# A change to a kernel

A Trainium2 kernel in raw Bass. Each change is traced through the code before it is run; then its result is given, and at the end why.

## The inputs

From the reference program:

~~~python
D_MODEL = 1024
BATCH = 1
SEQ = 1024
DEPTH = 1
DEC_BATCH = 8
DEC_SEQ = 1
PAST_LEN = 2048
PAGE_SIZE = 128
HEAD_DIM = 64
NSA_HEADS = 8
NSA_GROUPS = 2
HPG = NSA_HEADS // NSA_GROUPS
ROT_DIM = HEAD_DIM // 4
ROPE_THETA = 500000.0
CMP_BLK = 32
CMP_STRIDE = 16
CMP_HID = HEAD_DIM
SLC_BLK = 64
N_SEL = 16
WINDOW = 512
Q_BLK = 128
HG_HEADS = 4
HG_FDIM = 128
HG_IDIM = 128
HG_CHUNK = 64
D_FF = 2816
CONV_W = 3
EPS = 1e-6
NEG = -1e30
NSA_WIDTH = NSA_HEADS * HEAD_DIM
KV_WIDTH = NSA_GROUPS * HEAD_DIM
HG_FWIDTH = HG_HEADS * HG_FDIM
HG_IWIDTH = HG_HEADS * HG_IDIM
IN_SPLITS = (NSA_WIDTH, KV_WIDTH, KV_WIDTH, KV_WIDTH, KV_WIDTH, KV_WIDTH, KV_WIDTH, 3 * NSA_HEADS,
             HG_FWIDTH, HG_FWIDTH, HG_IWIDTH, HG_IWIDTH, D_MODEL, D_MODEL)
N_IN = sum(IN_SPLITS)
kernel_name = 'nsa_hgrn2_gated_hybrid_step'
~~~

The reference program's inputs, by name, type and shape:

~~~text
x_prompt: float32 [1, 1024, 1024]
x_sample: float32 [8, 1, 1024]
cache_cmp_k: float32 [1, 160, 128, 2, 64]
cache_cmp_v: float32 [1, 160, 128, 2, 64]
cache_slc_k: float32 [1, 160, 128, 2, 64]
cache_slc_v: float32 [1, 160, 128, 2, 64]
cache_win_k: float32 [1, 8, 512, 2, 64]
cache_win_v: float32 [1, 8, 512, 2, 64]
state_hgrn: float32 [1, 8, 4, 128, 128]
state_ffn_conv: float32 [1, 8, 2, 2816]
page_table: int32 [8, 16]
c_prompt: float32 [1, 1024]
c_sample: float32 [8, 1024]
ada_w: float32 [1, 1024, 6144]
ada_b: float32 [1, 6144]
norm_attn: float32 [1, 1024]
norm_ffn: float32 [1, 1024]
w_in: float32 [1, 1024, 5400]
q_gain: float32 [1, 64]
k_gain: float32 [1, 3, 64]
cmp_w1: float32 [1, 2, 2048, 64]
cmp_w2: float32 [1, 2, 64, 64]
cmp_pe: float32 [1, 2, 32, 64]
hg_lb: float32 [2, 512]
hg_norm: float32 [1, 128]
w_br_nsa: float32 [1, 512, 1024]
w_br_hg: float32 [1, 512, 1024]
w_out: float32 [1, 1024, 1024]
w_up: float32 [1, 1024, 5632]
conv_w: float32 [1, 3, 2816]
conv_b: float32 [1, 2816]
w_down: float32 [1, 2816, 1024]
~~~

## The kernel

This version passes the check below. Parts that the changes do not touch are left out, as marked.

~~~python
import math
import numpy as np
import concourse.bass as bass
import concourse.mybir as mybir
F32 = mybir.dt.float32
F32R = mybir.dt.float32r
BF16 = mybir.dt.bfloat16
I32 = mybir.dt.int32
U32 = mybir.dt.uint32
U8 = mybir.dt.uint8
ALU = mybir.AluOpType
ACT = mybir.ActivationFunctionType
AX = mybir.AxisListType
P = 128
D = 1024
KT = D // P
SEQ = 1024
NB = 8
TOK = SEQ + NB
TT = SEQ // P
CH = TOK // 3
# ... lines 22 to 38 left out
HGH = 4
DFF = 2816
FT = DFF // P
# ... lines 42 to 52 left out
        self.kind, self.t, self.h, self.lo, self.n, self.last = kind, t, h, lo, n, last
# ... lines 54 to 57 left out
        self.sem, self.base, self.n, self.per = sem, 0, 0, None
    def link(self, eng, ins):
        self.n += 1
        ins.then_inc(self.sem, 1)
        eng.wait_ge(self.sem, self.base + self.n)
    def enter(self, i, per):
        self.before = self.base + self.n
# ... lines 65 to 106 left out
def allocate(nc):
# ... lines 108 to 119 left out
    x, x_short = region("xT", KT * TOK)
    s.xT, s.xT_r = view(x, 0, KT, TOK), x_short(0, KT, TOK)
    s.hT = sb("hT", [P, KT, TOK], F32R)
    s.ring, s.ring_short = region("ring", 8192)
# ... lines 124 to 130 left out
    s.vec = sb("vec", [P, 80], F32)
    s.conv = sb("conv", [P, 4, FT], F32)
# ... lines 133 to 138 left out
    s.psall = nc.alloc_psum_tensor("psall", [P, 8 * 512], F32)
    s.ps = [s.psall[:, 512 * i:512 * (i + 1)] for i in range(8)]
    s.stage_sems = []
    def sem(name):
        s.stage_sems.append(nc.alloc_semaphore(name))
        return s.stage_sems[-1]
    s.sem = sem
# ... lines 146 to 148 left out
    s.oN = view(s.work, 0, 4, TOK)
    s.oH = view(s.work, 4128, 4, TOK)
    s.qT = view(s.work, 8256, 4, TOK)
    s.ksT = view(s.work, 12384, TOK)
    s.kwT = view(s.work, 13416, TOK)
# ... lines 154 to 166 left out
def view(t, start, *shape):
    n = 1
    for x in shape:
        n *= x
    v = t[:, start:start + n]
    if len(shape) == 1:
        return v
    names = "abcd"[:len(shape)]
    return v.rearrange(f"p ({' '.join(names)}) -> p {' '.join(names)}", **dict(zip(names, shape)))
def bc(ap, shape):
    return ap.to_broadcast(list(shape))
def high(eng, hi, src):
    return eng.tensor_copy(hi, src)
def low(eng, lo, src, hi):
    return eng.tensor_tensor(lo, src, hi, ALU.subtract)
def product(pe, out, w, x, first, last):
    pe.matmul(out, w[0], x[0], start=first, stop=False)
    pe.matmul(out, w[0], x[1], start=False, stop=False)
    return pe.matmul(out, w[1], x[0], start=False, stop=last)
class Norm:
    def __init__(self, s, name, A, shift, t, lo, sq, logs, rstd, part, banks):
        self.s, self.A, self.shift, self.t, self.lo = s, A, shift, t, lo
        self.sq, self.logs, self.rstd, self.part, self.banks = sq, logs, rstd, part, banks
        self.squared, self.summed, self.rstd_ready = (s.sem(f"{name}_{x}") for x in ("squared", "summed", "rstd"))
# ... lines 191 to 194 left out
    def sum(self, pe, k):
        pe.wait_ge(self.squared, k + 1)
        for c in range(3):
            last = pe.matmul(self.s.ps[self.banks[c]][:, 0:CH], self.s.ones[:, :], self.sq[k % 2][:, c * CH:(c + 1) * CH],
                             start=(k == 0), stop=(k == KT - 1))
        last.then_inc(self.summed, 1)
    def root(self, act):
        s = self.s
        act.wait_ge(self.summed, KT)
        for c in range(3):
            last = act.activation(self.logs[:, c * CH:(c + 1) * CH], s.ps[self.banks[c]][:, 0:CH], ACT.Ln,
                                  bias=s.eps[:, 0:1], scale=1.0 / D)
        s.act_chain.link(act, last)
        act.activation(self.rstd, self.logs, ACT.Exp, scale=-0.5).then_inc(self.rstd_ready, 1)
        act.wait_ge(self.rstd_ready, 1)
# ... lines 210 to 215 left out
    def scale_and_take_low(self, v):
        s, ch, t = self.s, self.s.dve_chain, self.t
        dec = slice(SEQ, TOK)
        part = self.part
        ch.link(v, v.tensor_tensor(part, s.xT[:, :, dec], self.A[:, :, 1:NB + 1], ALU.mult))
        ch.link(v, v.tensor_tensor(part, part, bc(self.rstd[:, dec].unsqueeze(1), (P, KT, NB)), ALU.mult))
        ch.link(v, v.tensor_tensor(t[:, :, dec], part, s.mod[:, self.shift:self.shift + KT, 1:NB + 1], ALU.add))
        ch.link(v, high(v, s.hT[:, :, dec], t[:, :, dec]))
        ch.link(v, low(v, self.lo[:, :, dec], t[:, :, dec], s.hT[:, :, dec]))
# ... lines 225 to 228 left out
        for k in range(KT):
            v.scalar_tensor_tensor(out=t[:, k, 0:SEQ], in0=s.xT[:, k, 0:SEQ], scalar=self.A[:, k, 0:1],
                                   in1=self.rstd[:, 0:SEQ], op0=ALU.mult, op1=ALU.mult).then_inc(self.scaled, 1)
# ... lines 232 to 234 left out
def stage_modulation(nc, s, T, norm, projections):
    x_tm = view(s.work, 0, TT + 1, D)
    rows = view(s.work, 9216, P)
    crow = view(s.work, 9344, P)
    c_tm = view(s.work, 9472, D)
    add_f = view(s.work, 10496, 2, P)
    panel = [view(s.ring, 2048 * i, KT, 256) for i in range(4)]
# ... lines 242 to 250 left out
    with nc.Block() as block:
# ... lines 252 to 267 left out
        def _(act):
# ... lines 269 to 279 left out
            act.dma_start(s.rope[0:NB, TT, :], T["c_rope"][SEQ:TOK]).then_inc(x_in, 16)
# ... lines 281 to 338 left out
        def _(v):
# ... lines 340 to 349 left out
            v.tensor_copy(s.vec[:, 0:73], s.ps[2][:, 0:73]).then_inc(evac_v, 1)
            v.tensor_copy(s.conv[:, :, :], view(s.ps[3], 0, 4, FT)).then_inc(evac_v, 1)
# ... lines 352 to 363 left out
def finish_modulation(s, v, first, end, ps):
    n = end - first
    s.dve_chain.link(v, v.tensor_tensor(s.mod[:, first:end, :], view(ps, 0, n, 9),
                                        bc(s.vec[:, first:end].unsqueeze(2), (P, n, 9)), ALU.add))
def scale_gain(s, v, A, scale, gain):
    ch = s.dve_chain
    ch.link(v, v.tensor_scalar(A[:, :, :], s.mod[:, scale:scale + KT, :], 1.0, None, ALU.add))
    ch.link(v, v.tensor_tensor(A[:, :, :], A[:, :, :], bc(s.vec[:, gain:gain + KT].unsqueeze(2), (P, KT, 9)), ALU.mult))
class TokenMajorWeights:
    def __init__(self, s, T):
        self.groups = ((C_Q, 512), (C_KC, 384), (C_VS, 408), (C_HI, 512))
        home, short = (s.work, s.ring), (s.work_short, s.ring_short)
# ... lines 376 to 383 left out
    def take_high(self, v, g):
        v.wait_ge(self.loaded[g], 16)
        high(v, self.hi[g], self.raw[g]).then_inc(self.cut, 1)
    def take_low(self, pool, g):
        pool.wait_ge(self.cut, g + 1)
        low(pool, self.lo[g], self.raw[g], self.hi[g]).then_inc(self.split, 1)
def stage_token_major(nc, s, T, weights, norm):
    groups, raw, w_hi, w_lo, w_loaded = weights.groups, weights.raw, weights.hi, weights.lo, weights.loaded
    cut, split = weights.cut, weights.split
# ... lines 393 to 402 left out
    squared, summed, rstd_ready = s.sem("t_squared"), s.sem("t_summed"), s.sem("t_rstd")
# ... lines 404 to 407 left out
    with nc.Block() as block:
        @block.gpsimd
        def _(pool):
            weights.take_low(pool, 1)
            for g in (2, 3):
                pool.wait_ge(mm, (g - 1) * NT)
                weights.load(pool, g)
                weights.take_low(pool, g)
        @block.sync
        def _(sp):
            weights.load(sp, 1)
# ... lines 419 to 447 left out
        def _(pe):
# ... lines 449 to 465 left out
            for u in range(UNITS):
# ... lines 467 to 473 left out
                if u == 0:
                    for k in range(KT):
                        pe.wait_ge(norm.ready, k + 1)
                        for first in range(n_psum):
                            cols = slice(first * P, (first + 1) * P)
                            last = product(pe, s.ps[first][:, 0:w], (s.hT[:, k, cols], s.xT_r[:, k, cols]),
# ... lines 480 to 486 left out
                for k in range(KT):
                    last = product(pe, s.ps[u % n_psum][0:n, 0:w], (s.hT[:, k, cols], s.xT_r[:, k, cols]),
# ... lines 489 to 492 left out
        def _(act):
# ... lines 494 to 506 left out
            for u in range(UNITS):
# ... lines 508 to 541 left out
                act.activation(st[0:n, 16:24], st[0:n, 8:16], ACT.Exp, scale=-0.5).then_inc(rstd_ready, 1)
        @block.vector
        def _(v):
# ... lines 545 to 550 left out
            weights.take_high(v, 1)
            for u in range(3 * NT):
                if u in (NT + 6, 2 * NT + 6):
                    v.wait_ge(mm, (u // NT) * NT)
                    weights.take_high(v, u // NT + 1)
# ... lines 556 to 571 left out
                v.wait_ge(rstd_ready, u + 1)
                shape = (n, kinds, heads, HD)
                rstd = st[0:n, 16:16 + kinds * heads].rearrange("p (k h) -> p k h", k=kinds).unsqueeze(3)
# ... lines 575 to 581 left out
                ch.link(v, v.tensor_tensor(dst, parts(ps, P if g == 2 else 0), bc(rstd, shape), ALU.mult))
                v.nop().then_inc(dve_free, 1)
                for kd in range(kinds):
                    row = s.gain[0:n, gain + (kd if g else 0), :].unsqueeze(1)
                    last = v.tensor_tensor(dst[:, kd], dst[:, kd], bc(row, (n, heads, HD)), ALU.mult)
                ch.link(v, last)
                for kd in range(kinds):
                    x = dst[:, kd, :, 0:16]
                    a, b = (r[0:n, kd * 128:kd * 128 + heads * 16].rearrange("p (h c) -> p h c", c=16) for r in rot)
                    v.tensor_tensor(a, x, bc(s.rope[0:n, t, 0:16].unsqueeze(1), (n, heads, 16)), ALU.mult)
                    ch.link(v, v.tensor_tensor(b, x, bc(s.rope[0:n, t, 16:32].unsqueeze(1), (n, heads, 16)), ALU.mult))
# ... lines 593 to 601 left out
def stage_compress(nc, s, T):
    rows = [view(s.ring, 2048 * a, CMP_STRIDE, P) for a in range(2)]
    pairs = [view(s.ring, 4096 + 2048 * a, NG, 8, P) for a in range(2)]
# ... lines 605 to 769 left out
def stage_prompt_attention(nc, s, T):
    prob = [view(s.ring, 1024 * i, 1024) for i in range(2)]
    probT = [view(s.ring, 2048 + 1024 * i, 1024) for i in range(2)]
    o_tm = [view(s.ring, 4096 + 512 * i, 512) for i in range(2)]
    part = view(s.ring, 5120, 512)
    top = view(s.ring, 5632, 2, 8)
    total = view(s.ring, 5648, 4, 8)
    coef = view(s.ring, 5680, 8)
    cmp_add = view(s.work, 23880, 256).bitcast(BF16).rearrange("p (t n) -> p t n", t=TT)
    cmp_add_f = view(s.ring, 6144, TT, HD)
    cmp_mul = view(s.ring, 6656, TT, HD)
    score = [s.psall[:, 1024 * i:1024 * (i + 1)] for i in range(2)]
# ... lines 782 to 819 left out
    with nc.Block() as block:
# ... lines 821 to 831 left out
        def _(pe):
            def scores(u):
                wait(pe, exped, u.i - 1)
                ps = score[u.i % 2]
                if u.kind == 0:
                    for g in range(NG):
                        pe.matmul(ps[:, 512 * g:512 * g + 256], s.identb[:, :],
                                  bc(cmp_add[:, u.t, :].unsqueeze(1), (P, HPG, HD)), start=True, stop=False)
# ... lines 840 to 864 left out
            for u, nxt in steps():
# ... lines 866 to 871 left out
                for c, c0, n in u.chunks:
                    wait(pe, moved[c % 2], done_chunks(c) - 1)
                    out = turn_ps[c % 2]
                    for k in range(n):
# ... lines 876 to 879 left out
                        else:
                            src = o_tm[u.t % 2] if u.kind == 3 else prob[u.i % 2]
# ... lines 882 to 937 left out
        def _(v):
            ch = s.dve_chain
            def maxima(u):
# ... lines 941 to 954 left out
                v.tensor_tensor(by_group(pr[:, 0:512]), heads, bc(most.unsqueeze(3), (P, NG, HPG, HD)),
# ... lines 956 to 958 left out
                ch.link(v, v.tensor_tensor(e, e, bc(cmp_mul[:, u.t, :].unsqueeze(1), (P, NH, HD)), ALU.mult))
# ... lines 960 to 962 left out
            def combine(u):
# ... lines 964 to 969 left out
                by = bc(coef.rearrange("p (g j) -> p g j", g=NG).unsqueeze(3), (P, NG, HPG, HD))
                if u.kind == 0:
# ... lines 972 to 974 left out
                    v.tensor_tensor(pairs(o_tm[u.t % 2]), src, by, ALU.mult).then_inc(combined, 1)
                else:
                    v.wait_ge(combined, u.branch)
                    ch.link(v, v.tensor_tensor(pairs(part), src, by, ALU.mult))
                    v.tensor_tensor(o_tm[u.t % 2], o_tm[u.t % 2], part, ALU.add).then_inc(combined, 1)
# ... lines 980 to 996 left out
def stage_decode_attention(nc, s, T):
    ROWS = NB * NH
    BUFS = 4
    buf = [view(s.ring, 2048 * i, 16, P) for i in range(BUFS)]
    of = [(b + 2) % BUFS for b in range(NB)]
    win_keys = [view(s.ring, 512 * b, 4, P) for b in range(NB)]
    win_vals = [view(s.ring, 4096 + 512 * b, 4, P) for b in range(NB)]
# ... lines 1004 to 1037 left out
    O = s.psall[0:NH, 6 * 512:8 * 512].rearrange("p (b c) -> p b c", c=P)
    with nc.Block() as block:
# ... lines 1040 to 1187 left out
        def _(act):
            ch = s.act_chain
            exps = [0]
            def exp_rows(weights, bias, total, new):
                exps[0] += 1
                act.wait_ge(v_to_a, exps[0])
                ch.link(act, act.activation(weights, weights, ACT.Exp, bias=bias, accum_out=total))
# ... lines 1195 to 1207 left out
        def _(v):
# ... lines 1209 to 1232 left out
            def compressed_weights():
# ... lines 1234 to 1237 left out
                ch.link(v, v.tensor_copy(grp_all[0:NC_S, :].rearrange("p (x j) -> p x j", j=HPG),
                                         bc(grp[0:NC_S, :].unsqueeze(2), (NC_S, NB * NG, HPG))))
# ... lines 1240 to 1246 left out
            def select():
# ... lines 1248 to 1250 left out
                mine, other = bc(imp.unsqueeze(2), (ROWS, NS_S, NS_S)), bc(imp.unsqueeze(1), (ROWS, NS_S, NS_S))
# ... lines 1252 to 1283 left out
            for g in range(NG):
                half = slice(g * HD, (g + 1) * HD)
                v.tensor_copy(qbd[half].rearrange("p (b g j) -> p b g j", g=NG, j=HPG)[:, :, g, :],
                              s.qT[half, :, SEQ:TOK].rearrange("p j b -> p b j"))
            v.tensor_copy(knew[:, 0, :], s.ksT[:, SEQ:TOK])
            ch.link(v, v.tensor_copy(knew[:, 1, :], s.kwT[:, SEQ:TOK]))
# ... lines 1290 to 1305 left out
            ch.link(v, v.tensor_tensor(blocks(rows), blocks(s.psall[0:ROWS, 0:2048]),
                                       bc(pen[:, 0:32].unsqueeze(1).unsqueeze(3), (ROWS, 16, 32, 4)), ALU.add))
# ... lines 1308 to 1316 left out
            for g in range(NG):
                half = slice(g * HD, (g + 1) * HD)
                last = v.tensor_copy(s.oN[half, :, SEQ:TOK].rearrange("p j b -> p b j"),
                                     s.ps[5][half, 0:ROWS].rearrange("p (b g j) -> p b g j", g=NG, j=HPG)[:, :, g, :])
            ch.link(v, last)
def stage_hgrn(nc, s, T, next_weights):
    kinds = (C_HQ, C_HF, C_HG)
    w_in = T["w_in"][0].rearrange("(k p) n -> p k n", p=P)
    raw = [view(s.ring, 2048 * i + 1024, KT, P) for i in range(2)]
    w_hi, w_lo = ([s.ring_short(2048 * i + at, KT, P) for i in range(2)] for at in (0, 1024))
    q, k, b, sg = ([view(s.work, 8256 + 4128 * par + 1032 * i, TOK) for par in range(2)] for i in range(4))
    E = view(s.ring, 4096, SEQ)
    state = view(s.ring, 5120, NB, P)
    vb = view(s.ring, 6144, NB, P)
    S = view(s.ring, 7168, TT, P)
# ... lines 1332 to 1334 left out
    o_tm = view(s.work, 21360 + 1024, TT, P)
# ... lines 1336 to 1338 left out
    dec, dec_d, ssq, rstd, lnv = (st[:, 24 + 8 * i:32 + 8 * i] for i in range(5))
    od, sqd, lnd, rstd_d, part = (st[:, 64 + 8 * i:72 + 8 * i] for i in range(5))
# ... lines 1341 to 1350 left out
    rstd_ready, o_ready, o_scaled, o_turned, o_read = (s.sem(f"g_{n}") for n in ("rstd", "o", "o_scaled", "o_turned", "o_read"))
# ... lines 1352 to 1355 left out
    with nc.Block() as block:
        @block.sync
        def _(sp):
            sp.dma_start(kdT.bitcast(I32), T["c_levels"]).then_inc(masks_in, 16)
            for h in range(HGH):
# ... lines 1361 to 1364 left out
            sp.wait_ge(projected, SLOTS * HGH)
            next_weights.load(sp, 0, 0)
        @block.gpsimd
        def _(pool):
# ... lines 1369 to 1373 left out
            def take_low(j):
                pool.wait_ge(cut, j + 1)
                low(pool, w_lo[j % 2], raw[j % 2], w_hi[j % 2]).then_inc(split, 1)
# ... lines 1377 to 1379 left out
            for r in range(HGH + 1):
                h = r - 1
                if r < HGH:
# ... lines 1383 to 1386 left out
                if r < HGH - 1:
# ... lines 1388 to 1391 left out
                if r < HGH - 1:
                    take_low(3 * r + 4)
                if 1 <= r < HGH:
                    load_states(r)
            pool.wait_ge(states_out, 32 * HGH)
        @block.tensor
        def _(pe):
            def project(r, u):
# ... lines 1400 to 1405 left out
                cols = slice(c * CH, (c + 1) * CH)
                for i in range(KT):
                    last = product(pe, s.ps[c][:, 0:CH], (w_hi[j % 2][:, i, :], w_lo[j % 2][:, i, :]),
                                   (s.hT[:, i, cols], s.xT_r[:, i, cols]), i == 0, i == KT - 1)
                last.then_inc(projected, 1)
            def attend(h, u):
# ... lines 1412 to 1442 left out
                if u == 8:
# ... lines 1444 to 1447 left out
                    for c in range(TT):
                        out = s.ps[6 + c // 4][:, (c % 4) * P:(c % 4 + 1) * P]
                        last = pe.matmul(out, AT[:, c, :], s.vhi[:, c, h * P:(h + 1) * P], start=True, stop=(c == 0))
                        if c:
                            last = pe.matmul(out, s.oH[:, h, c * P:(c + 1) * P], S[:, c - 1, :], start=False, stop=True)
                    last.then_inc(o_ready, 1)
            def turn_output(h):
                pe.wait_ge(o_scaled, h + 1)
                for c in range(TT):
                    last = pe.transpose(s.ps[6 + c // 4][:, (c % 4) * P:(c % 4 + 1) * P], o_tm[:, c, :], s.ident[:, :])
                last.then_inc(o_turned, 1)
            for r in range(HGH + 1):
# ... lines 1460 to 1466 stand in the diff
            turn_output(HGH - 1)
        @block.scalar
        def _(act):
            ch = s.act_chain
            func = (ACT.Copy, ACT.Sigmoid, ACT.Silu)
            def halves(u):
                m = 64 >> u
                return E[:, 0:SEQ].rearrange("p (b h m) -> p b h m", h=2, m=m)
            def evacuate(r, u):
                kind, c = u // 3, u % 3
                dst = (q, b, sg)[kind][r % 2]
                act.wait_ge(projected, SLOTS * r + u + 1)
                act.activation(dst[:, c * CH:(c + 1) * CH], s.ps[c][:, 0:CH], func[kind]).then_inc(evac, 1)
            def attend(h, u):
# ... lines 1481 to 1489 left out
                if u == 2:
                    act.wait_ge(kd_turned, h + 1)
                    act.activation(kdT.rearrange("p c n -> p (c n)"), s.psall[:, 6 * 512:8 * 512],
                                   ACT.Copy).then_inc(kd_copied, 1)
                    act.wait_ge(diff, JOBS * h + 5)
                    act.activation(dec_d, b[p][:, SEQ:TOK], ACT.Exp)
                    act.activation(E, b[p][:, 0:SEQ], ACT.Exp).then_inc(exped, 1)
                if u == 8:
                    act.wait_ge(dec_sum, h + 1)
                    ch.link(act, act.activation(lnd, s.ps[5][:, NB:2 * NB], ACT.Ln, bias=s.eps[:, 0:1], scale=1.0 / P))
                    act.activation(rstd_d, lnd, ACT.Exp, scale=-0.5).then_inc(rstd_ready, 1)
# ... lines 1501 to 1506 left out
                    act.activation(rstd, lnv, ACT.Exp, scale=-0.5).then_inc(rstd_ready, 1)
            act.wait_ge(lb_sub, 1)
            act.activation(st[:, 8:16], st[:, 8:16], ACT.Exp).then_inc(lb_exp, 1)
            for r in range(HGH + 1):
                for u in range(SLOTS):
                    if r >= 1:
                        attend(r - 1, u)
                    if r < HGH:
# ... lines 1515 to 1519 left out
        def _(v):
            ch = s.dve_chain
            rows = s.vec[:, 64:72].rearrange("p (a r) -> p a r", a=2)
            pair = st[:, 8:16].rearrange("p (a r) -> p a r", a=2)
            ch.link(v, v.tensor_tensor(most, rows[:, 0], rows[:, 1], ALU.max))
            v.tensor_tensor(pair, rows, bc(most.unsqueeze(1), (P, 2, 4)), ALU.subtract).then_inc(lb_sub, 1)
# ... lines 1526 to 1533 left out
            def cut_weights(j):
                v.wait_ge(w_loaded[j % 2], 16 * (j // 2 + 1))
                wait(v, projected, 3 * (j - 1))
                high(v, w_hi[j % 2], raw[j % 2]).then_inc(cut, 1)
            cut_weights(0)
            cut_weights(1)
            def forget(r, u):
                p = r % 2
                j = 3 * r + u // 3 + 1
                if u % 3 == 2 and 2 <= j < 3 * HGH:
# ... lines 1544 to 1554 left out
            def pick(h, u):
                for half in range(2):
                    v.wait_ge(level, 2 * (8 * h + u) + half + 1)
                    v.copy_predicated(AT[:, 4 * half:4 * half + 4, :], bc(masks[:, u, :].unsqueeze(1), (P, 4, P)),
                                      view(s.ps[3 + half], 0, 4, P)).then_inc(picked, 1)
            def attend(h, u):
                p = h % 2
                chunks = lambda x: x[:, 0:SEQ].rearrange("p (c n) -> p c n", n=P)
                if u < 7:
# ... lines 1564 to 1566 left out
                    v.tensor_tensor(blocks(E), blocks(b[p]), bc(blocks(b[p])[:, :, m - 1:m], (P, 512 // m, 2 * m)),
# ... lines 1568 to 1571 left out
                if u < 7:
                    if u == 2:
                        v.wait_ge(kd_turned, h + 1)
                    if u == 1:
                        wait(v, o_turned, h)
                    if u >= 2:
                        v.wait_ge(level, 2 * (8 * h + u - 2) + 2)
                    v.wait_ge(exped, JOBS * h + job[u] + 1)
                    v.tensor_tensor(halves(X[u % 2])[:, :, 0], halves(k[p])[:, :, 0], halves(E)[:, :, 0], ALU.mult)
                    ch.link(v, v.tensor_tensor(halves(X[u % 2])[:, :, 1], halves(q[p])[:, :, 1], halves(E)[:, :, 1],
# ... lines 1582 to 1587 stand in the diff
                                    ALU.subtract).then_inc(diff, 1)
                    v.wait_ge(exped, JOBS * h + 3)
                    v.wait_ge(level, 2 * 8 * h + 2)
                    ch.link(v, v.tensor_tensor(X[0], k[p][:, 0:SEQ], E[:, 0:SEQ], ALU.mult))
                    v.nop().then_inc(kd_ready, 1)
                if u == 2:
                    v.nop().then_inc(diff, 1)
                    v.wait_ge(exped, JOBS * h + 5)
                    v.tensor_copy(dec, chunks(E)[:, :, P - 1])
                    ch.link(v, v.tensor_tensor(s.oH[:, h, 0:SEQ], q[p][:, 0:SEQ], E[:, 0:SEQ], ALU.mult))
                if u == 3:
                    v.wait_ge(updates, h + 1)
                    wait(v, states_out, 32 * h)
                    src = view(s.psall, 6 * 512, TT, P)
                    ch.link(v, v.tensor_copy(S[:, 0, :], src[:, 0, :]))
                    for c in range(1, TT):
                        ch.link(v, v.scalar_tensor_tensor(out=S[:, c, :], in0=S[:, c - 1, :], scalar=dec[:, c:c + 1],
                                                          in1=src[:, c, :], op0=ALU.mult, op1=ALU.add))
                    v.nop().then_inc(states, 1)
                if u == 5:
                    v.wait_ge(dec_in, 32 * (h + 1))
                    v.tensor_tensor(vb, vb, bc(k[p][:, SEQ:TOK].unsqueeze(2), (P, NB, P)), ALU.mult)
                    ch.link(v, v.tensor_tensor(state, state, bc(dec_d.unsqueeze(2), (P, NB, P)), ALU.mult))
                    v.tensor_tensor(state, state, vb, ALU.add).then_inc(new_state, 1)
                if u == 7:
# ... lines 1613 to 1626 stand in the diff
                                       in1=sg[h % 2][:, 0:SEQ], op0=ALU.mult, op1=ALU.mult).then_inc(o_read, 1)
            for r in range(HGH + 1):
                for u in range(SLOTS):
                    if r >= 1:
# ... lines 1631 to 1636 stand in the diff
    def __init__(self, s, T):
        self.raw = [view(t, at + 2048, 2, KT, P) for t, at in ((s.ring, 0), (s.work, 16512))]
        self.hi, self.lo = ([short(at + o, 2, KT, P) for short, at in ((s.ring_short, 0), (s.work_short, 16512))]
                            for o in (0, 2048))
        self.loaded = [s.sem(f"x_loaded{i}") for i in range(2)]
        self.w_in = T["w_in"][0].rearrange("(k p) n -> p k n", p=P)
    def load(self, sp, n, h):
        for branch, c in enumerate((C_GA, C_GB)):
            sp.dma_start(self.raw[h][:, branch], self.w_in[:, :, bass.ds(c + n * P, P)]).then_inc(self.loaded[h], 16)
def stage_mix(nc, s, T, gate_weights):
# ... lines 1647 to 1650 left out
    w_br = [view(t, at + 4096, 2, 4, P) for t, at in ((s.ring, 0), (s.work, 16512))]
    panel = [view(s.ring, 5120 + 1024 * i, KT, P) for i in range(2)]
    sig = [view(s.work, 21632 + 1032 * i, TOK) for i in range(2)]
    part = view(s.work, 23696, TOK)
    mix = view(s.work, 8256, KT * TOK)
# ... lines 1656 to 1659 left out
    with nc.Block() as block:
# ... lines 1661 to 1686 left out
        def _(pool):
            with pool.Fori(0, KT // 2) as i:
                for h in range(2):
                    pool.wait_ge(cut, 2 * i + h + 1)
                    low(pool, w_lo[h], raw[h], w_hi[h]).then_inc(split, 1)
        @block.tensor
        def _(pe):
# ... lines 1694 to 1699 left out
            with pe.Fori(0, KT // 2) as i:
                for h in range(2):
                    n = 2 * i + h
                    pe.wait_ge(split, n + 1)
                    for kind in range(4):
                        branch = kind // 2
                        for c in range(3):
                            cols = slice(c * CH, (c + 1) * CH)
                            out = s.ps[3 * (kind % 2) + c][:, 0:CH]
                            pe.wait_ge(free_v if kind % 2 else free_a, 6 * n + 3 * branch + c + 1)
                            if kind % 2 == 0:
                                for k in range(KT):
                                    last = product(pe, out, (w_hi[h][:, branch, k, :], w_lo[h][:, branch, k, :]),
                                                   (s.hT[:, k, cols], s.xT_r[:, k, cols]), k == 0, k == KT - 1)
                            else:
                                src = s.oH if branch else s.oN
# ... lines 1716 to 1722 left out
        def _(act):
            act.sem_inc(free_a, 3)
            with act.Fori(0, KT // 2) as i:
                for h in range(2):
                    n = 2 * i + h
                    for branch in range(2):
                        act.wait_ge(free_v, 6 * n + (3 if branch else 1))
                        for c in range(3):
                            act.wait_ge(product_done, 12 * n + 6 * branch + c + 1)
                            act.activation(sig[branch][:, c * CH:(c + 1) * CH], s.ps[c][:, 0:CH],
                                           ACT.Sigmoid).then_inc(free_a, 1)
        @block.vector
        def _(v):
            ch = s.dve_chain
            v.sem_inc(free_v, 3)
            def cut_weights(h, times):
                v.wait_ge(loaded[h], 80 * times)
                high(v, w_hi[h], raw[h]).then_inc(cut, 1)
            def body(n, h, i, more):
                for branch in range(2):
                    for c in range(3):
                        v.wait_ge(free_a, 6 * n + 3 * branch + c + 4)
                        v.wait_ge(product_done, 12 * n + 6 * branch + c + 4)
                        cols = slice(c * CH, (c + 1) * CH)
                        at = mix[:, bass.ds(n * TOK + c * CH, CH)]
                        ch.link(v, v.tensor_tensor(part[:, cols] if branch else at, sig[branch][:, cols],
                                                   s.ps[3 + c][:, 0:CH], ALU.mult))
                        v.nop().then_inc(free_v, 1)
                        if branch:
                            v.tensor_tensor(at, at, part[:, cols], ALU.add)
                if more:
                    cut_weights(h, i + 2)
            cut_weights(0, 1)
            cut_weights(1, 1)
            with v.Fori(0, KT // 2 - 1) as i:
                ch.enter(i, 12)
                for h in range(2):
                    body(2 * i + h, h, i, True)
            ch.leave(KT // 2 - 1)
            for h in range(2):
                body(KT - 2 + h, h, 0, False)
# ... lines 1764 to 1766 left out
def stage_out_projection(nc, s, T, norm):
    w = T["w_out"].rearrange("(k p) n -> p k n", p=P)
    mix, mix_hi, mix_lo = view(s.work, 8256, KT, TOK), s.work_short(16512, KT, TOK), s.work_short(8256, KT, TOK)
    raw = [view(s.ring, 2048 * i + 1024, KT, P) for i in range(2)]
    w_hi, w_lo = ([s.ring_short(2048 * i + at, KT, P) for i in range(2)] for at in (0, 1024))
    part = view(s.ring, 4096, NB)
# ... lines 1773 to 1777 left out
    with nc.Block() as block:
# ... lines 1779 to 1787 left out
        def _(pool):
            for n in range(KT):
                if n == 1:
                    for k in range(2, KT, 3):
                        pool.wait_ge(mix_cut, k + 1)
                        low(pool, mix_lo[:, k, :], mix[:, k, :], mix_hi[:, k, :]).then_inc(mix_ready_p, 1)
                pool.wait_ge(cut, n + 1)
                low(pool, w_lo[n % 2], raw[n % 2], w_hi[n % 2]).then_inc(split, 1)
        @block.tensor
        def _(pe):
            for n in range(KT):
                pe.wait_ge(split, n + 1)
                if n == 0:
                    for k in range(KT):
# ... lines 1802 to 1805 left out
                        for c in range(3):
                            cols = slice(c * CH, (c + 1) * CH)
                            last = product(pe, s.ps[c][:, 0:CH], (w_hi[0][:, k, :], w_lo[0][:, k, :]),
# ... lines 1809 to 1811 left out
                for c in range(3 if n else 0):
                    cols = slice(c * CH, (c + 1) * CH)
                    wait(pe, added, 3 * n + c - BANKS + 1)
                    for k in range(KT):
                        last = product(pe, s.ps[(3 * n + c) % BANKS][:, 0:CH], (w_hi[n % 2][:, k, :], w_lo[n % 2][:, k, :]),
# ... lines 1817 to 1830 left out
        def _(v):
            ch = s.dve_chain
            def cut_weights(n):
                v.wait_ge(loaded[n % 2], 16 * (n // 2 + 1))
                high(v, w_hi[n % 2], raw[n % 2]).then_inc(cut, 1)
            cut_weights(0)
            cut_weights(1)
            for k in range(KT):
                if k % 3 != 2:
                    v.wait_ge(mix_cut, k + 1)
                    low(v, mix_lo[:, k, :], mix[:, k, :], mix_hi[:, k, :]).then_inc(mix_ready, 1)
            v.wait_ge(x_in, 16)
            for n in range(KT):
                for c in range(3):
                    ps = s.ps[(3 * n + c) % BANKS]
                    v.wait_ge(made, 3 * n + c + 1)
                    m = CH if c < 2 else CH - NB
                    at = s.xT[:, n, c * CH:c * CH + m]
# ... lines 1849 to 1852 left out
                ch.link(v, v.tensor_tensor(part, ps[:, m:CH], s.mod[:, G1 + n, 1:NB + 1], ALU.mult))
                ch.link(v, v.tensor_tensor(s.xT[:, n, SEQ:TOK], s.xT[:, n, SEQ:TOK], part, ALU.add))
# ... lines 1855 to 1857 left out
class UpWeights:
    def __init__(self, s, T):
        self.raw = [view(s.ring, 4096 * f + 2048, 2, KT, P) for f in range(2)]
        self.split = [[s.ring_short(4096 * f + 2048 * i, 2, KT, P) for i in range(2)] for f in range(2)]
# ... lines 1862 to 1865 left out
    def load(self, sp, f, h):
        for part in range(2):
            sp.dma_start(self.raw[h][:, part], self.w_up[:, :, bass.ds(part * DFF + f * P, P)]).then_inc(self.loaded[h], 16)
# ... lines 1869 to 1872 left out
def stage_ffn(nc, s, T, up_weights, norm):
    GR = FT // 2
    w_dn = T["w_down"].rearrange("(g e p) n -> p (g e) n", e=2, p=P)
    hi, lo = s.hT, s.work_short(0, KT, TOK)
    a = [view(s.work, 12384 + 2064 * i, 2, TOK) for i in range(2)]
    aH, aL = ([s.work_short(at + 2064 * i, 2, TOK) for i in range(2)] for at in (8256, 12384))
    u = view(s.work, 16512, SEQ + 2)
    y = view(s.work, 17540, TOK)
    tails = view(s.work, 18572, FT * (NB + 2))
    bufT = view(s.work, 18792, FT * 2 * NB)
    dec = view(s.work, 19144, KT, NB)
# ... lines 1884 to 1889 stand in the diff
    u_made, v_made, d_made, added = s.sem("f_u_made"), s.sem("f_v_made"), s.sem("f_d_made"), s.sem("f_added")
    buf_out, turned, copied, out = s.sem("f_buf_out"), s.sem("f_turned"), s.sem("f_copied"), s.sem("f_out")
    u_read, v_read, silu_done, conv_a, conv_v = (s.sem(f"f_{n}") for n in ("u_read", "v_read", "silu", "conv_a", "conv_v"))
    conv = s.conv[:, :, :].rearrange("p j f -> p (j f)")
    x = s.xT
    def groups(eng, body, per=None, ch=None):
        body(0, 0, True, False)
        with eng.Fori(0, GR // 2) as i:
            if ch:
                ch.enter(i, per)
            body(2 * i + 1, 1, True, True)
            body(2 * i + 2, 0, True, True)
        if ch:
            ch.leave(GR // 2)
        body(GR, 1, False, True)
    with nc.Block() as block:
        @block.sync
        def _(sp):
            def load_down(g):
                sp.wait_ge(d_made, 24 * g + 1)
                sp.dma_start(raw_d, w_dn[:, bass.ds(2 * g, 2), :]).then_inc(dn_in, 16)
            up_weights.load_ahead(sp)
            sp.wait_ge(copied, 1)
            with sp.Fori(0, GR - 1) as g:
                for h in range(2):
                    f = 2 * g + 2 + h
# ... lines 1916 to 1922 stand in the diff
            sp.wait_ge(out, 32)
        @block.gpsimd
        def _(pool):
            pool.dma_start(T["s_cf"][0, :, 0], T["state_ffn_conv"][0, :, 1]).then_inc(buf_out, 16)
            def low_up(f, h):
                pool.wait_ge(up_cut, f + 1)
                low(pool, wu[h][1], raw_u[h], wu[h][0]).then_inc(up_split, 1)
            def body(g, par, up, down):
                if up:
                    low_up(2 * g + 1, 1)
                if down:
                    pool.wait_ge(dn_cut, g)
                    low(pool, wd[1], raw_d, wd[0]).then_inc(dn_split, 1)
# ... lines 1936 to 1941 stand in the diff
                body(2 * i + 1, 1, True, True)
# ... lines 1943 to 1949 stand in the diff
            pe.sem_inc(d_made, 1)
            pe.wait_ge(up_weights.rows_in, 16)
            for f in range(FT):
                last = pe.transpose(s.ps[6][:, f * 16:(f + 1) * 16], rows[0:2 * NB, f * P:(f + 1) * P],
                                    s.ident[0:2 * NB, 0:2 * NB])
            last.then_inc(turned, 1)
            pe.wait_ge(copied, 1)
            def body(g, par, up, down):
                for h in range(2 if up else 0):
                    f = 2 * g + h
                    pe.wait_ge(up_split, f + 1)
                    if isinstance(f, int) and f == 0:
                        pe.wait_ge(u_read, 1)
                        pe.wait_ge(v_read, 1)
                        for k in range(KT):
                            pe.wait_ge(norm.ready, k + 1)
                            for part, made in enumerate((u_made, v_made)):
                                for c in range(3):
                                    cols = slice(c * CH, (c + 1) * CH)
                                    last = product(pe, s.ps[3 * part + c][:, 0:CH], [w[:, part, k, :] for w in wu[h]],
                                                   (hi[:, k, cols], lo[:, k, cols]), k == 0, k == KT - 1)
                                    if k == KT - 1:
                                        last.then_inc(made, 1)
                        continue
                    for part, (read, made) in enumerate(((u_read, u_made), (v_read, v_made))):
                        pe.wait_ge(read, 3 * f + 1)
                        for c in range(3):
                            cols = slice(c * CH, (c + 1) * CH)
                            for k in range(KT):
                                last = product(pe, s.ps[3 * part + c][:, 0:CH], [w[:, part, k, :] for w in wu[h]],
# ... lines 1980 to 1985 stand in the diff
                        for c in range(3):
# ... lines 1987 to 1993 stand in the diff
            pe.wait_ge(added, 24 * GR + 2)
            for f in range(FT):
                if f % 4 == 0 and f >= 8:
                    pe.wait_ge(copied, f // 4)
                last = pe.transpose(s.ps[6 + f // 4 % 2][0:NB + 2, (f % 4) * P:(f % 4 + 1) * P],
                                    tails[:, f * 10:(f + 1) * 10], s.ident[:, :])
                if f % 4 == 3 or f == FT - 1:
                    last.then_inc(turned, 1)
        @block.scalar
        def _(act):
# ... lines 2004 to 2007 left out
            def body(g, par, up, down):
                for h in range(2 if up else 0):
                    f = 2 * g + h
                    act.wait_ge(conv_v, f + 1)
                    for c in range(3):
                        m = CH if c < 2 else CH - NB
                        act.wait_ge(u_made, 3 * f + c + 1)
                        last = act.activation(u[:, 2 + c * CH:2 + c * CH + m], s.ps[c][:, 0:m], ACT.Copy)
                        if c < 2:
                            last.then_inc(u_read, 1)
                    ch.link(act, last)
                    act.activation(tails[:, bass.ds(10 * f, 2)], s.ps[2][:, m - 2:m], ACT.Copy)
                    ch.link(act, act.activation(tails[:, bass.ds(10 * f + 2, NB)], s.ps[2][:, m:CH], ACT.Copy))
                    act.nop().then_inc(u_read, 1)
                    tap, bias = conv[:, bass.ds(2 * FT + f, 1)], conv[:, bass.ds(3 * FT + f, 1)]
                    act.wait_ge(v_read, 3 * f + 1)
                    act.activation(y[:, 0:SEQ], u[:, 2:SEQ + 2], ACT.Identity, scale=tap, bias=bias)
                    act.activation(y[:, SEQ:TOK], tails[:, bass.ds(10 * f + 2, NB)], ACT.Identity, scale=tap,
                                   bias=bias).then_inc(conv_a, 1)
                    act.wait_ge(conv_v, f + 2)
                    act.activation(y, y, ACT.Silu).then_inc(silu_done, 1)
            groups(act, body, 8, ch)
        @block.vector
        def _(v):
# ... lines 2032 to 2034 left out
            def cut_up(f, h, times):
                v.wait_ge(up_in[h], 32 * times)
                if not (isinstance(f, int) and f < 2):
                    v.wait_ge(v_made, 3 * (f - 1))
                high(v, wu[h][0], raw_u[h]).then_inc(up_cut, 1)
            v.wait_ge(turned, 1)
            v.tensor_copy(bufT.rearrange("p (f j b) -> p f j b", j=2, b=NB),
                          view(s.ps[6], 0, FT, NB, 2).rearrange("p f b j -> p f j b")).then_inc(copied, 1)
# ... lines 2043 to 2048 left out
            def convolve(f):
                v.wait_ge(conv_a, f + 1)
                taps = [conv[:, bass.ds(j * FT + f, 1)] for j in range(2)]
# ... lines 2052 to 2055 left out
                yd = y[:, SEQ:TOK]
# ... lines 2057 to 2060 left out
            def hidden(f, h, par):
                whole, hi, lo = (t[par][:, h, :] for t in (a, aH, aL))
                v.wait_ge(silu_done, f + 1)
                for c in range(3):
                    cols = slice(c * CH, (c + 1) * CH)
                    v.wait_ge(v_made, 3 * f + c + 1)
                    last = v.tensor_tensor(whole[:, cols], y[:, cols], s.ps[3 + c][:, 0:CH], ALU.mult)
                    if c < 2:
                        last.then_inc(v_read, 1)
                ch.link(v, last)
                v.nop().then_inc(v_read, 1)
                ch.link(v, high(v, hi, whole))
                low(v, lo, whole, hi).then_inc(a_ready, 1)
# ... lines 2074 to 2080 stand in the diff
                if up:
                    convolve(2 * g)
# ... lines 2083 to 2088 stand in the diff
                        for c in range(3):
                            m = CH if c < 2 else CH - NB
                            ps = s.ps[6 + (3 * n + c) % 2]
                            v.wait_ge(d_made, 24 * (g - 1) + 3 * n + c + 2)
                            if c == 2:
                                ch.link(v, v.tensor_tensor(dec[:, n, :], dec[:, n, :], ps[:, m:CH], ALU.add))
                            at = x[:, n, c * CH:c * CH + m]
                            v.scalar_tensor_tensor(out=at, in0=ps[:, 0:m], scalar=s.mod[:, G2 + n, 0:1], in1=at,
                                                   op0=ALU.mult, op1=ALU.add).then_inc(added, 1)
                if up:
                    hidden(2 * g + 1, 1, par)
            body(0, 0, True, False)
            with v.Fori(0, GR // 2 - 1) as i:
                ch.enter(i, 2 * (8 + KT))
                body(2 * i + 1, 1, True, True)
                body(2 * i + 2, 0, True, True)
            ch.leave(GR // 2 - 1)
            body(GR - 2, 1, True, True)
            body(GR - 1, 0, True, True, more=False)
            body(GR, 1, False, True)
            v.wait_ge(added, 24 * GR + 2)
            ch.link(v, v.tensor_tensor(dec, dec, s.mod[:, G2:G2 + KT, 1:NB + 1], ALU.mult))
            ch.link(v, v.tensor_tensor(x[:, :, SEQ:TOK], x[:, :, SEQ:TOK], dec, ALU.add))
            for g in range((FT + 3) // 4):
                n = min(4, FT - 4 * g) * P
                v.wait_ge(turned, g + 2)
                v.tensor_copy(rows[0:NB + 2, 512 * g:512 * g + n], s.ps[6 + g % 2][0:NB + 2, 0:n]).then_inc(copied, 1)
def stage_output(nc, s, T):
    y = [view(s.ring, 1024 * i, D) for i in range(2)]
# ... lines 2118 to 2152 left out
def program(nc, T):
    s = allocate(nc)
    projections = TokenMajorWeights(s, T)
    norm = Norm(s, "n1", s.A1, SH1, s.xT, s.xT_r, [view(s.work, 10760 + 1032 * i, TOK) for i in range(2)],
                view(s.work, 12824, TOK), view(s.work, 13856, TOK), view(s.work, 14888, KT, NB), (1, 6, 7))
# ... lines 2158 to 2166 left out
    norm = Norm(s, "n2", s.A2, SH2, view(s.work, 0, KT, TOK), s.work_short(0, KT, TOK),
                [view(s.ring, 4104 + 1032 * i, TOK) for i in range(2)], view(s.ring, 6168, TOK),
                view(s.work, 24768, TOK), view(s.work, 25800, KT, NB), (5, 6, 7))
# ... lines 2170 to 2176 left out
_OUTS = [("y_prompt", (1, SEQ, D)), ("y_sample", (NB, 1, D)),
         ("p_ck", (1, 1, SEQ, NG, HD)), ("p_cv", (1, 1, SEQ, NG, HD)), ("p_sk", (1, 1, SEQ, NG, HD)),
         ("p_sv", (1, 1, SEQ, NG, HD)), ("p_wk", (1, 1, WIN, NG, HD)), ("p_wv", (1, 1, WIN, NG, HD)),
         ("p_hg", (1, 1, HGH, P, P)), ("p_cf", (1, 1, 2, DFF)),
         ("s_ck", (1, NB, 1, NG, HD)), ("s_cv", (1, NB, 1, NG, HD)), ("s_sk", (1, NB, 1, NG, HD)),
         ("s_sv", (1, NB, 1, NG, HD)), ("s_wk", (1, NB, WIN, NG, HD)), ("s_wv", (1, NB, WIN, NG, HD)),
         ("s_hg", (1, NB, HGH, P, P)), ("s_cf", (1, NB, 2, DFF))]
def kernel(**inputs):
# ... lines 2185 to 2195 left out
    T["x_spill"] = nc.dram_tensor("x_spill", (P, KT, TOK), F32).ap()
# ... lines 2197 to 2205 left out
~~~

## The check

Each version is built for the chip and then run in the instruction-level simulator with its race detector on. The run must end, and the outputs must be finite and agree with the reference within bounds. A version can fail by a data race, a semaphore race, a deadlock, NaN or inf, wrong values, a read of memory that it has not written, or a refusal by the build. The simulator fills memory that was never written with NaN and refuses most reads of bytes that still belong to an earlier tile.

## Change 1, to the kernel above

~~~diff
--- before.py
+++ after.py
@@ -1460,7 +1460,7 @@
                 for u in range(SLOTS):
                     if r < HGH:
                         project(r, u)
-                    if u == 0 and r >= 2:
+                    if u == 1 and r >= 2:
                         turn_output(r - 2)
                     if r >= 1:
                         attend(r - 1, u)
@@ -1582,6 +1582,8 @@
                                                ALU.mult))
                     v.nop().then_inc(x_ready, 1)
                 if u == 0 and h >= 1:
+                    scale_output(h - 1)
+                if u == 1 and h >= 1:
                     finish(h - 1)
                 if u == 1:
                     v.tensor_tensor(chunks(E), chunks(b[p]), bc(chunks(b[p])[:, :, P - 1:P], (P, TT, P)),
@@ -1613,14 +1615,15 @@
                     v.wait_ge(dec_out, h + 1)
                     ch.link(v, v.tensor_copy(od, s.ps[5][:, 0:NB]))
                     v.tensor_tensor(sqd, od, od, ALU.mult).then_inc(dec_sq, 1)
-                if u == 8:
-                    v.wait_ge(rstd_ready, 2 * h + 1)
-                    ch.link(v, v.scalar_tensor_tensor(out=part, in0=od, scalar=s.vec[:, 72:73], in1=rstd_d,
-                                                      op0=ALU.mult, op1=ALU.mult))
-                    v.tensor_tensor(s.oH[:, h, SEQ:TOK], part, sg[p][:, SEQ:TOK], ALU.mult)
-                    v.wait_ge(rstd_ready, 2 * h + 2)
-                    v.tensor_tensor(o_tm, view(s.psall, 6 * 512, TT, P), bc(rstd.unsqueeze(2), (P, TT, P)),
-                                    ALU.mult).then_inc(o_scaled, 1)
+            def scale_output(h):
+                p = h % 2
+                v.wait_ge(rstd_ready, 2 * h + 1)
+                ch.link(v, v.scalar_tensor_tensor(out=part, in0=od, scalar=s.vec[:, 72:73], in1=rstd_d,
+                                                  op0=ALU.mult, op1=ALU.mult))
+                v.tensor_tensor(s.oH[:, h, SEQ:TOK], part, sg[p][:, SEQ:TOK], ALU.mult)
+                v.wait_ge(rstd_ready, 2 * h + 2)
+                v.tensor_tensor(o_tm, view(s.psall, 6 * 512, TT, P), bc(rstd.unsqueeze(2), (P, TT, P)),
+                                ALU.mult).then_inc(o_scaled, 1)
             def finish(h):
                 v.wait_ge(o_turned, h + 1)
                 v.scalar_tensor_tensor(out=s.oH[:, h, 0:SEQ], in0=s.psall[:, 6 * 512:8 * 512], scalar=s.vec[:, 72:73],
@@ -1631,6 +1634,7 @@
                         attend(r - 1, u)
                     if r < HGH:
                         forget(r, u)
+            scale_output(HGH - 1)
             finish(HGH - 1)
             v.wait_ge(o_read, HGH)
 class GateWeights:
@@ -1884,6 +1888,7 @@
     rows = up_weights.rows
     raw_d = view(s.work, 19208 + 2048, 2, D)
     wd = [s.work_short(19208 + 2048 * i, 2, D) for i in range(2)]
+    raw_last, wd_last = view(s.ring, 2048, 2, D), [s.ring_short(2048 * i, 2, D) for i in range(2)]
     raw_u, wu, up_in, load_up = up_weights.raw, up_weights.split, up_weights.loaded, up_weights.load
     dn_in, up_cut, dn_cut = s.sem("f_dn_in"), s.sem("f_up_cut"), s.sem("f_dn_cut")
     up_split, dn_split, a_ready = s.sem("f_up_split"), s.sem("f_dn_split"), s.sem("f_a_ready")
@@ -1916,7 +1921,8 @@
                     sp.wait_ge(v_made, 3 * (f - 1))
                     load_up(sp, f, h)
                 load_down(g)
-            load_down(GR - 1)
+            sp.wait_ge(v_made, 3 * (FT - 1))
+            sp.dma_start(raw_last, w_dn[:, 2 * GR - 2:2 * GR, :]).then_inc(dn_in, 16)
             sp.wait_ge(copied, 1 + (FT + 3) // 4)
             sp.dma_start(T["p_cf"][0, 0], rows[0:2, :]).then_inc(out, 16)
             sp.dma_start(T["s_cf"][0, :, 1], rows[2:2 + NB, :]).then_inc(out, 16)
@@ -1936,6 +1942,9 @@
                 if up:
                     if up != "last":
                         low_up(2 * g + 2, 0)
+                    else:
+                        pool.wait_ge(dn_cut, GR)
+                        low(pool, wd_last[1], raw_last, wd_last[0]).then_inc(dn_split, 1)
             low_up(0, 0)
             body(0, 0, True, False)
             with pool.Fori(0, GR // 2 - 1) as i:
@@ -1943,7 +1952,6 @@
                 body(2 * i + 2, 0, True, True)
             body(GR - 2, 1, True, True)
             body(GR - 1, 0, "last", True)
-            body(GR, 1, False, True)
             pool.wait_ge(buf_out, 16)
         @block.tensor
         def _(pe):
@@ -1980,6 +1988,7 @@
                                                (hi[:, k, cols], lo[:, k, cols]), k == 0, k == KT - 1)
                             last.then_inc(made, 1)
                 if down:
+                    weights = wd if up else wd_last
                     pe.wait_ge(dn_split, g)
                     pe.wait_ge(a_ready, 2 * g)
                     for n in range(KT):
@@ -1987,7 +1996,7 @@
                             cols = slice(c * CH, (c + 1) * CH)
                             pe.wait_ge(added, 24 * (g - 1) + 3 * n + c + 1)
                             for e in range(2):
-                                last = product(pe, s.ps[6 + (3 * n + c) % 2][:, 0:CH], [w[:, e, n * P:(n + 1) * P] for w in wd],
+                                last = product(pe, s.ps[6 + (3 * n + c) % 2][:, 0:CH], [w[:, e, n * P:(n + 1) * P] for w in weights],
                                                (aH[1 - par][:, e, cols], aL[1 - par][:, e, cols]), e == 0, e == 1)
                             last.then_inc(d_made, 1)
             groups(pe, body)
@@ -2074,7 +2083,7 @@
             def body(g, par, up, down, more=True):
                 if up:
                     cut_up(2 * g + 1, 1, g + 1)
-                if down:
+                if down and up:
                     v.wait_ge(dn_in, 16 * g)
                     v.wait_ge(d_made, 24 * (g - 1) + 1)
                     high(v, wd[0], raw_d).then_inc(dn_cut, 1)
@@ -2083,6 +2092,10 @@
                     hidden(2 * g, 0, par)
                     if more:
                         cut_up(2 * g + 2, 0, g + 2)
+                    else:
+                        v.wait_ge(dn_in, 16 * GR)
+                        v.wait_ge(v_made, 3 * (FT - 1))
+                        high(v, wd_last[0], raw_last).then_inc(dn_cut, 1)
                     convolve(2 * g + 1)
                 if down:
                     for n in range(KT):
~~~

### Trace

**Step 1. Inventory in diff order.**
- HGRN tensor queue: `turn_output(r - 2)` moves from slot 0 to slot 1 (banks 6-7, `o_scaled`, `o_turned`).
- HGRN vector, slots 0 and 1: `scale_output(h - 1)` joins slot 0 and `finish(h - 1)` moves to slot 1 (`o_tm`, `sg`, `s.oH`, `o_read`).
- HGRN vector, slot 8: the block becomes `scale_output(h)`, with a last call after the loops.
- FFN buffers: `raw_last` is ring words 2048..4095. `wd_last` starts at ring 0 and 2048.
- FFN sync queue: `load_down(GR - 1)` becomes a wait on `v_made` and a load into `raw_last`, still on `dn_in`.
- FFN gpsimd: the last low part moves into `body(GR - 1, 0, "last", True)`, and `body(GR, ...)` goes.
- FFN tensor queue: `weights = wd if up else wd_last`.
- FFN vector: `if down and up`, plus a cut of `raw_last` when `more` is false.

**Step 2. HGRN: can the tensor and vector queues wait on each other?**
Take r=2, so h=1. The vector queue in `attend(1, 0)` passes its slot 0 products, then `scale_output(0)` waits `rstd_ready` 1 and 2. These come from the scalar queue's `attend(0, 8)` at r=1, which lies behind both queues.
`o_scaled` reaches 1. The tensor queue at r=2, u=1 runs `project(2, 1)` and then `turn_output(0)`, which waits `o_scaled` 1.
The vector queue in `attend(1, 1)` meets `wait(v, o_turned, h)`, value 1, before the slot 1 products. The transpose stands ahead of the tensor queue's `attend(1, 1)`, so it needs nothing from the vector queue's slot 1.
At r=3 the values are `rstd_ready` 4 and `o_scaled` 2. At r=4 they are 6 and 3. After the loops head 3 uses 8 and 4. The printed waits form no cycle.

**Step 3. HGRN: are the moved reads still of the right data?**
`od` is rewritten only in `attend(h + 1, 7)`, after `scale_output(h)` in the same queue. `rstd_d` is rewritten in the scalar queue's slot 8 behind `dec_sum`, which follows that vector slot 7.
`o_tm` for head h is written in `attend(h + 1, 0)`. `X[1]` is on the same bytes, so their next write is the slot 1 products in `attend(h + 1, 1)`, which stand behind the wait for `o_turned` h+1.
Does evacuation overwrite `sg` early? At r=h+2 kind 2 starts at u=6 and targets `sg[h % 2]`. `finish(h)` now runs at u=1 of that same r. The scalar queue's guard is in lines 1481 to 1489, which are left out, so it cannot be quoted; `o_read` is still incremented five slots earlier.

**Step 4. HGRN: banks 6-7.**
Head h's output stays there longer. The next printed user is `kd_turned`, and `kd_ready` is incremented at the end of vector slot 1, after `finish`. In slot 0 the projection uses bank 0 and the tensor queue's level products write banks 3-4. The Trainium skill's PSUM page makes two engines in one bank and quadrant an error, and no printed slot 0 access reaches banks 6-7 beside the scale.
The slot 0 difference into `E` now precedes the wait on `rstd_ready`. Where the scalar queue sends its squares is in lines 1501 to 1506, left out, so nothing is concluded from it.

**Step 5. FFN: may ring 0..4095 be taken for the last weights?**
FT is 22 and GR is 11. Half 0 of the up weights holds even f, the last being f=20. The load waits `v_made` at `3 * (FT - 1)` = 63, which is f=0..20 complete, three increments each. The `u_made` products of f=20 precede them on the tensor queue, so both parts of half 0 have been read.
The cut also waits 63 before writing ring 0..2047. Half 1, used by f=21, starts at ring 4096. `raw_last` holds 2 x 1024 words and coincides with `wd_last[1]`, as `raw_d` does with `wd[1]`. The bytes are free.

**Step 6. FFN: counts of the cut and split.**
The vector bodies 1..10 raise `dn_cut` to 10, and the `else` branch of body 10 makes it 11. Gpsimd waits 10 for `wd`, then `GR` = 11 for `wd_last`, so `dn_split` reaches 11.
The tensor body 11 has `up` False, selects `wd_last`, and waits `dn_split` 11. The vector body 11 skips the cut. The counts agree, and no added instruction uses the chain counter, so `ch.enter` is untouched.
Does the new vector wait for 176 block f=20? It stands after `hidden(20, ...)`. The load needs only `v_made` 63, which the tensor queue reaches before `hidden(20, ...)` can finish. It cannot block.

**Step 7. FFN: what orders the last two loads on `dn_in`?**
Both increment `dn_in` by 16. `load_down(9)` waits `d_made` 24*9+1 = 217 and brings the total to 160. The new load brings it to 176. Between them sync has only `sp.wait_ge(v_made, 3 * (FT - 1))`.
The removed call waited `d_made` 24*10+1 = 241. That meant group 9's product was done, hence `dn_split` 10, `dn_cut` 10, and the vector wait for 160 passed. So each earlier load was ordered after the previous wait.

**Step 8. Does `v_made` 63 imply that wait by another route?**
The tensor queue's f=20 needs `up_split` 21, `u_read` 61 and `v_read` 61.
- `up_split` 21 is `low_up(20, 0)` in gpsimd body 9, which stands behind `dn_cut` 9 only.
- `up_cut` 21 is the vector queue's `cut_up(20, 0, ...)` in body 9.
- `v_read` 61 follows `hidden(19, ...)`, the end of vector body 9.
- `u_read` 61 follows the scalar queue's f=19.

The vector wait `v.wait_ge(dn_in, 16 * g)` with g=10 is in body 10, after all of these. The tensor queue runs f=20 before group 9's down product, so `v_made` can reach 63 with the vector queue still short of 160 and the group 9 load still in flight.

**Step 9. Consequence.**
With both loads open, `dn_in` starts at 144 and the wait for 160 can be met by a mixture of increments. The Trainium skill's DMA page says completion is not FIFO per issuing engine, that two DMAs in flight on one semaphore let the later one's early increments fill the count, and that each in-flight slot needs its own semaphore. Issue from one sync queue does not order the two loads' increments of `dn_in`.
`high(v, wd[0], raw_d)` could then read `raw_d` before it has landed. Twenty microseconds or so of f=20 products probably hide this in time, but no semaphore enforces it.

**Step 10. Weighing.**
The HGRN move closes on the printed lines, apart from the left-out guards. The FFN buffers and counts close. The unclosed place is the wait for 160 on `dn_in`, which increments of two unordered loads can meet. An ordering check should report that as a semaphore race before any wrong value appears. A pass remains possible if the check judges only by the times reached.

Verdict before the run: it fails with a semaphore race (chance of passing: 22 in 100).

### Result

The version failed with a semaphore race.

~~~text
SemaphoreRace: SP (I-13109) increments semaphore 183:f_dn_in from 160 to 176 and is not ordered after DVE (I-15837)'s wait for it >= 160, which can be met by SP (I-13105) (incremented it to 160) and also by this update: on hardware the wait may pass after either.
~~~

## Trying a fix

Steps 7 to 9 found it: SP (I-13109) is the `raw_last` load, 160 to 176; SP (I-13105) is group 9's load; DVE (I-15837) waits for 160. The new load must follow that wait. `dn_cut` at `GR - 1` proves it passed, without another semaphore.

~~~diff
--- before.py
+++ after.py
@@ -1923,4 +1923,5 @@
                 load_down(g)
             sp.wait_ge(v_made, 3 * (FT - 1))
+            sp.wait_ge(dn_cut, GR - 1)
             sp.dma_start(raw_last, w_dn[:, 2 * GR - 2:2 * GR, :]).then_inc(dn_in, 16)
             sp.wait_ge(copied, 1 + (FT + 3) // 4)
~~~

Vector body 10 raises `dn_cut` to 10 by the cut behind its wait for 160, so the last load becomes ordered after that wait. That cut needs `d_made` 217 and loads already issued, so no cycle arises. The eleventh cut needs the new load and cannot precede the added wait. The buffers stay separate. The main risk is a hidden HGRN fault: the left-out squares may use `E`, and the guard of `sg` is unseen. Chance of passing: 83 in 100.

The patched version passed the check.

The run confirms that the patched version passes the check, HGRN move included; it was not run on a chip. The patch cures the fault: the last load now waits for the vector queue's cut of group 9. "The new load must follow that wait" is stricter than the rule: it could instead follow the increments that the wait counts, by a wait of the sync queue for 160 on `dn_in`, or `raw_last` could have its own semaphore. The forecast's `E` risk was a guess at left-out lines.

## Why change 1 failed

The rule that decides the case: an increment that a wait does not count is safe when it is ordered after that wait, or after the increments that the wait counts. The new load had neither order.

Before the change `load_down(GR - 1)` waited `d_made` 24*10+1 = 241. Group 9's down product needs `dn_split` 10, hence `dn_cut` 10, hence the passed wait.

A chip is exposed too. The Trainium skill's DMA page says that a DMA's increments come from engines finishing independently, so a later load can fill the count while `raw_d` is partly stale. The gap of f=20's products makes that unlikely; not run.

The trace in hindsight. The forecast before the run was right. Step 8 decides it: 63 on `v_made` does not imply that the wait for 160 has passed. Step 7's 217, 241, 160 and 176 recount correctly.

In step 8 "behind `dn_cut` 9 only" is right as to `dn_cut`. Gpsimd body 9 also waits `up_cut` 20 and 21; neither depends on the wait for 160.

Step 9's "Twenty microseconds or so" is an estimate, not run. Steps 3 and 4 left the `sg` guard and the scalar squares open on left-out lines. The patched version keeps the HGRN move and passes, which settles those doubts for the simulator only. The trace named no second fault.

To carry over. When a DMA that shares a counting semaphore is issued earlier under a new guard, check that the guard implies that the previous wait on that semaphore has passed, or that the increments it counts have all landed, besides checking that the buffer is free and the totals agree.
